# A change to a kernel

A Trainium2 kernel in Tile. Each change is traced through the code before it is run; then its result is given, and at the end why.

## The inputs

From the reference program:

~~~python
D_MODEL = 1024
BATCH = 1
SEQ = 512
DEPTH = 2
GRID_W = 64
CTX_LEN = 256
EPS = 1e-6
F32 = jnp.float32
MIX_WIDTH = D_MODEL
GROUP_W = MIX_WIDTH // 4
A_WIDTH = GROUP_W
A_HD = 64
A_HEADS = A_WIDTH // A_HD
MLP_CHUNK = 128
B_WIDTH = GROUP_W
B_HD = 64
B_HEADS = B_WIDTH // B_HD
GATE_RANK = 16
GATE_TEMP = 16.0
GLA_CHUNK = 64
C_WIDTH = GROUP_W
S5_IN = 16
S5_GROUPS = C_WIDTH // S5_IN
S5_STATE = 64
DT_MIN = 1e-3
DT_MAX = 1e-1
D_WIDTH = GROUP_W
MLA_HEADS = 4
MLA_NOPE = 64
MLA_ROPE = 32
MLA_V = D_WIDTH // MLA_HEADS
MLA_Q_RANK = 224
MLA_KV_RANK = 96
ROPE_BASE = 10000.0
Q_BLOCK = 128
D_FF = 2816
CONV_W = 3
A_COLS = 2 * A_WIDTH
B_COLS = 4 * B_WIDTH + 2 * GATE_RANK
C_COLS = C_WIDTH
D_COLS = MLA_Q_RANK + MLA_KV_RANK + MLA_ROPE
IN_COLS = A_COLS + B_COLS + C_COLS + D_COLS
SPLITS = (A_COLS, A_COLS + B_COLS, A_COLS + B_COLS + C_COLS)
kernel_name = "hybrid_headgroup_diffusion_block"
~~~

The reference program's inputs, by name, type and shape:

~~~text
x: float32 [1, 512, 1024]
c: float32 [1, 1024]
ctx: float32 [1, 256, 1024]
c_ctx: float32 [1024]
w_mod: float32 [2, 1024, 6144]
b_mod: float32 [2, 6144]
g_pre_mix: float32 [2, 1024]
g_post_mix: float32 [2, 1024]
g_pre_ffn: float32 [2, 1024]
g_post_ffn: float32 [2, 1024]
w_in: float32 [2, 1024, 2176]
sgu_norm: float32 [2, 4, 64]
sgu_w: float32 [2, 4, 128, 128]
sgu_b: float32 [2, 4, 128]
gla_w_gate: float32 [2, 2, 16, 256]
gla_b_gate: float32 [2, 2, 256]
gla_norm: float32 [2, 4, 64]
s5_a_re: float32 [2, 2, 16, 64]
s5_a_im: float32 [2, 2, 16, 64]
s5_log_dt: float32 [2, 2, 16]
s5_b_re: float32 [2, 2, 16, 64, 16]
s5_b_im: float32 [2, 2, 16, 64, 16]
s5_c_re: float32 [2, 2, 16, 16, 64]
s5_c_im: float32 [2, 2, 16, 16, 64]
s5_d: float32 [2, 16, 16]
s5_w_glu: float32 [2, 256, 256]
s5_b_glu: float32 [2, 256]
mla_q_norm: float32 [2, 224]
mla_w_uq: float32 [2, 224, 384]
mla_kv_norm: float32 [2, 96]
mla_w_ukv: float32 [2, 96, 512]
w_out: float32 [2, 1024, 1024]
ffn_w_up: float32 [2, 1024, 5632]
ffn_conv_w: float32 [2, 3, 5632]
ffn_conv_b: float32 [2, 5632]
ffn_w_down: float32 [2, 2816, 1024]
~~~

## The kernel

This version passes the check below. Parts that the changes do not touch are left out, as marked.

~~~python
from contextlib import nullcontext
from types import SimpleNamespace
import numpy as np
import concourse.bass as bass
import concourse.tile as tile
from concourse import mybir
F32 = mybir.dt.float32
F32R = mybir.dt.float32r
I32 = mybir.dt.int32
U8 = mybir.dt.uint8
AF = mybir.ActivationFunctionType
ALU = mybir.AluOpType
AX = mybir.AxisListType
PSUM = bass.MemoryType.PSUM
L = 2
D = 1024
NX, NCX = 512, 256
T = NX + NCX
KT = D // 128
FF = 2816
MFF = FF // 128
EPS = 1e-6
CHUNKS = [6, 6, 6, 4]
NCH = T // 8
KDVE = 5
PB = 3
AHD = 0
AHO = 0
KORDER = [0, 5, 1, 2, 6, 3, 4, 7]
WIN_U = ["cq", "q", "k", "vb", "r", "c", "ck", "ua", "va"]
def _offsets(sizes):
    off, o = {}, 0
    for n, s in sizes:
        off[n] = (o, s)
        o += s
    return off, o
COLS, NCOLS = _offsets([
# ... lines 38 to 41 left out
SM, NSM = _offsets([
# ... lines 43 to 46 left out
CST, NCST = _offsets([("ident", 128), ("m2", 64), ("rope", 512), ("pk", 128)])
# ... lines 48 to 65 left out
WU, NW = w_units()
TAG_BUFS = {"pg": 2, "pb2": 1, "pb1": 2, "px2": 1, "pc1": 2, "pd2": 1, "pe2": 1, "pe1": 2, "pd1": 2, "pf": 6, "pn": 2, "pn4": 1, "pm": 3}
class Net:
    def __init__(self, tc, a):
        self.tc, self.nc, self.a = tc, tc.nc, a
        self.uid = 0
        self.nsplit, self.lo_pool = 0, True
        self.psd = {}
        self.gate = None
    def pool(self, name, bufs=1, space=None, side=None):
        kw = {} if space is None else {"space": space}
        if side:
            kw["side"] = side
        return self.tc.tile_pool(name=name, bufs=bufs, reuse_waits="tile", **kw)
    def t(self, pool, shape, tag, dt=F32, bufs=None):
        self.uid += 1
        bufs = bufs or TAG_BUFS.get(tag)
        kw = {} if bufs is None else {"bufs": bufs}
        return pool.tile(list(shape), dt, tag=tag, name=f"{tag}_{self.uid}", **kw)
    def col(self, l, name, j=0):
        o = COLS[name][0] + j
        return self.cols[l][:, o:o + 1]
    def load_sm(self, l, name, tile_ap, rows=(0, 128)):
        o, n = SM[name]
        self.nc.sync.dma_start(tile_ap, self.a["sm"][l, rows[0]:rows[1], o:o + n])
    def rsqrt(self, pool, src, n, scale, tag):
        nc = self.nc
        y = self.t(pool, [128, n], tag + "y")
        nc.vector.tensor_scalar(y[:], src, scale, EPS, op0=ALU.mult, op1=ALU.add)
        nc.gpsimd.tensor_tensor(y[:], y[:], self.mhalf[:, 0:1].to_broadcast([128, n]), op=ALU.pow)
        return y
    def bcast(self, out, colv):
        self.nc.tensor.matmul(out, colv.to_broadcast([128, 128]), self.ident, start=True, stop=True)
# ... lines 99 to 102 left out
        self.ident, self.m2 = cst[:, 0:128], cst[:, 128:192]
# ... lines 104 to 116 left out
    def load_w(self, l, key):
        o, nk, c = WU[key]
        raw = self.t(self.wp, [128, 2048], "raw", bufs=2)
        with self.behind(self.gate):
            self.nc.sync.dma_start(raw[:, :nk * c], self.a["w"][l, :, o:o + nk * c])
        return raw[:, :nk * c].rearrange("p (k c) -> p k c", k=nk)
    def split(self, src, n, ahead=0):
        with self.tc.high_priority(ahead) if ahead else nullcontext():
            return self.split_(src, n)
    def split_(self, src, n):
        nc = self.nc
        hi = self.t(self.wp, [128, 1024], "whi", F32R, bufs=3)
# ... lines 129 to 139 left out
    def mm3(self, out, pairs):
        n = len(pairs)
        for i, ((lh, ll), (rh, rl)) in enumerate(pairs):
            self.nc.tensor.matmul(out, lh, rh, start=i == 0, stop=False)
            self.nc.tensor.matmul(out, lh, rl, start=False, stop=False)
            self.nc.tensor.matmul(out, ll, rh, start=False, stop=i == n - 1)
    def gemm_fm(self, wv, nk, rhs, px, pc, groups):
        for g in groups:
            out = px[:, g * 256:(g + 1) * 256] if g < 2 else pc
            self.mm3(out, [((wv[0][:, k, :], wv[1][:, k, :]), rhs(k, g)) for k in range(nk)])
    def hrhs(self, k, g):
        return self.hh[g][:, k, :], self.hl[g][:, k, :]
    def mod_tile(self, l, m, after=None, pool1=False):
        nc = self.nc
        raw = self.t(self.wp, [128, D], "rawm", bufs=2)
        nc.sync.dma_start(raw[:], self.a["wmod"][l, m])
        with self.behind(after):
            self.mod_dot(l, raw[:], m, 0)
            if not pool1:
                self.mod_dot(l, raw[:], m, 1)
        if pool1:
            self.mod_dot_pool(l, raw[:], m, 1)
    def mod_tile_pool(self, l, m):
        raw, prod = (self.t(self.wp, [128, D], "rawm", bufs=2) for _ in range(2))
        with self.behind(self.gate):
            self.nc.sync.dma_start(raw[:], self.a["wmod"][l, m])
        for w, out in ((0, prod), (1, raw)):
            with self.behind(self.last_table):
                self.nc.gpsimd.tensor_tensor(out[:], raw[:], self.silu[:, w, :], op=ALU.mult)
            self.nc.scalar.activation(out[:], out[:], AF.Copy, accum_out=self.modacc[l][:, w, m:m + 1])
    def behind(self, after):
        return self.tc.issue_after(after.ins) if after is not None else nullcontext()
    def mod_dot(self, l, wt, m, w):
        junk = self.t(self.wp, [128, D], "junk", mybir.dt.bfloat16, bufs=1)
        self.nc.vector.scalar_tensor_tensor(junk[:], wt, 1.0, self.silu[:, w, :], op0=ALU.mult, op1=ALU.mult,
                                            accum_out=self.modacc[l][:, w, m:m + 1])
    def mod_dot_pool(self, l, wt, m, w):
        self.nc.gpsimd.tensor_tensor(wt, wt, self.silu[:, w, :], op=ALU.mult)
        self.nc.scalar.activation(wt, wt, AF.Copy, accum_out=self.modacc[l][:, w, m:m + 1])
    def mod_part(self, l, p, k0=0, k1=8, which=(0, 1)):
        nc = self.nc
        for w in which:
            v = self.modacc[l][:, w, p * 8 + k0:p * 8 + k1]
            nc.vector.tensor_tensor(v, v, self.cols[l][:, p * 8 + k0:p * 8 + k1], op=ALU.add)
            if p in (1, 4):
                g = COLS["gpm" if p == 1 else "gpf"][0]
                nc.vector.scalar_tensor_tensor(v, v, 1.0, self.cols[l][:, g + k0:g + k1], op0=ALU.add, op1=ALU.mult)
            if p in (2, 5):
                g = COLS["gqm" if p == 2 else "gqf"][0]
                nc.vector.tensor_tensor(v, v, self.cols[l][:, g + k0:g + k1], op=ALU.mult)
    def modc(self, l, part, k, g):
        return self.modacc[l][:, 1 if g == 2 else 0, part * 8 + k:part * 8 + k + 1]
    def feature_rstd(self, pool, psp, ptag, width, pv):
        nc = self.nc
        ps = self.t(psp, [128, width], ptag)
# ... lines 195 to 206 left out
    def pool_copy(self, pool, pb):
        sb = self.t(pool, [128, 256], "npb", bufs=2)
        self.nc.scalar.copy(sb[:], pb)
        return sb[:]
    def pre_norm(self, l, part, g, pv, pool, psp, ptag):
        self.modulate(l, part, g, pv, pool, self.feature_rstd(pool, psp, ptag, 512, pv))
    def modulate(self, l, part, g, pv, pool, pb):
# ... lines 214 to 216 left out
        for k in KORDER:
# ... lines 218 to 227 left out
            else:
                nc.vector.scalar_tensor_tensor(u[:], xk, sc, pb, op0=ALU.mult, op1=ALU.mult)
                nc.scalar.activation(hh, u[:], AF.Identity, bias=sh)
                nc.vector.scalar_tensor_tensor(hl, u[:], sh, hh.bitcast(F32), op0=ALU.add, op1=ALU.subtract)
    def new_h(self, g):
        self.hh[g] = self.t(self.hp, [128, KT, 256], f"hh{g}", F32R)
        self.hl[g] = self.t(self.hp, [128, KT, 256], f"hl{g}", F32R)
# ... lines 235 to 270 left out
        def tl(tag, shape=(128, n)):
            return self.t(p, shape, tag)
# ... lines 273 to 292 left out
        def at(ri, d, j, m=1):
            if d == 0:
                return pw[:, ri, 0, j:j + m, :]
            return pw[:, ri, 1, 8 - j - m + 1:8 - j + 1, :]
# ... lines 297 to 370 left out
            def ld(nm, tag):
                dst = tl(tag, (128, 16, 16))
                o = SM[nm][0] + d * 256
                with self.behind(self.gate):
                    nc.sync.dma_start(dst[:].rearrange("p a b -> p (a b)"), self.a["sm"][l, :, o:o + 256])
                return dst
# ... lines 377 to 402 left out
                def co(c):
                    return c[:, :, gs].rearrange("p j g -> p g j").unsqueeze(3).to_broadcast(sh)
# ... lines 405 to 422 left out
                def ce(c):
                    return c[:, d:d + 8, gs].rearrange("p j g -> p g j").unsqueeze(3).to_broadcast(sh2)
# ... lines 425 to 443 left out
    def mixer_c(self, l, uf, store, p, psp, p1, ctx_out):
# ... lines 445 to 447 left out
        tn = T if ctx_out else NX
# ... lines 449 to 455 left out
        U = self.t(p, [128, 16, NCH], "s5u")
# ... lines 457 to 462 left out
        V = self.t(p, [128, 1 + NCH, 32], "s5v")[:].rearrange("p k (r d g) -> p k r d g", r=2, d=2)
        nc.vector.memset(V[:, 0], 0.0)
        for d in range(2):
            for gh in range(2):
                E = self.t(p, [128, 8, 128], "s5e", bufs=2)
# ... lines 468 to 487 left out
        Q = self.t(p, [128, 2, 16, NCH], "s5a")[:].rearrange("p a b c -> p (a b c)")
        rev = lambda v: v.rearrange("p b (r c) -> p b r c", r=2)
        def step(src, dst, m, n):
            q = Q[:, :2 * n * 32].rearrange("p (j b c) -> p j b c", j=2, b=n)
            tt(q, lam[:, m - 1].unsqueeze(2).to_broadcast([128, 2, n, 32]),
               src.unsqueeze(1).to_broadcast([128, 2, n, 32]), op=ALU.mult)
            tt(dst, dst, q[:, 0], op=ALU.add)
            tt(rev(dst), rev(dst), rev(q[:, 1])[:, :, ::-1], op=ALU.add)
# ... lines 496 to 514 left out
        H = self.t(p, [128, 2, 16, NCH], "s5a")
# ... lines 516 to 526 left out
        Y = self.t(p, [128, 1 + NCH, 32], "s5v")[:, :64].rearrange("p a b -> p (a b)").rearrange(
            "p (t g o) -> p t g o", t=8, g=16)
        for g0 in range(0, 16, 4):
            G = self.t(p, [128, 2, 4, 128], "s5e", bufs=2)
            nc.sync.dma_start(G[:], ev["G"][:, :, g0:g0 + 4])
            TB = self.t(p, [128, 4, 128], "s5t", bufs=2)
# ... lines 533 to 561 left out
        for m in range(2):
# ... lines 563 to 571 left out
            store(m, th)
    def mixer_b(self, l, e, gl, pg, psp, ctx_out):
        nc = self.nc
        tt, ts, stt = nc.vector.tensor_tensor, nc.vector.tensor_scalar, nc.vector.scalar_tensor_tensor
        ni = 6 if ctx_out else 4
        tn = ni * 128
# ... lines 578 to 587 left out
        for hp in range(2):
# ... lines 589 to 690 left out
        tt(onv, onv, rs[:].unsqueeze(2).to_broadcast([128, 4 * ni, 64]), op=ALU.mult)
        yield
        rt = e.r
        hg = self.t(p, [128, 2], "bhg")
        o = COLS["gnb"][0]
        ts(hg[:], self.cols[l][:, o:o + 2], 0.5, None, op0=ALU.mult)
        for hp in range(2):
            th = self.t(pg, [128, 6, 4, 64], "bsc")[:].rearrange("p i h t -> p (i h t)")[:, :tn]
            nc.scalar.activation(th, rt[:, hp, :tn], AF.Tanh, scale=0.5)
            stt(rt[:, hp, :tn], th, 1.0, rt[:, hp, :tn], op0=ALU.add, op1=ALU.mult)
            ps = self.t(self.psp, [128, 1024], p2)
            for i in range(ni):
                nc.tensor.transpose(ps[:, i * 128:(i + 1) * 128],
                                    on[:, i, 2 * hp:2 * hp + 2, :].rearrange("p h v -> p (h v)"), self.ident)
            stt(rt[:, hp, :tn], ps[:, :tn], hg[:, hp:hp + 1], rt[:, hp, :tn], op0=ALU.mult, op1=ALU.mult)
    def mixer_a(self, l, ut, vt, wk, p, p2, ctx_out):
        nc = self.nc
        tt, stt = nc.vector.tensor_tensor, nc.vector.scalar_tensor_tensor
        ni = 6 if ctx_out else 4
        tn = ni * 128
        self.load_sm(l, "wsp", wk[:, :512])
        self.load_sm(l, "bsp", wk[:, 512:768])
# ... lines 713 to 722 left out
        vv = vt[:, :ni].rearrange("p i (h d) -> p (i h) d", d=64)
        tt(vv, vv, rs[:].unsqueeze(2).to_broadcast([128, 4 * ni, 64]), op=ALU.mult)
        for hp in range(2):
            ps = self.t(self.psp, [128, 1024], p2)
            for hr in range(2):
                h = 2 * hp + hr
                for i in range(ni):
                    nc.tensor.matmul(ps[hr * 64:hr * 64 + 64, i * 128:(i + 1) * 128], vt[:, i, h * 64:h * 64 + 64],
                                     ws[:, h, :], start=True, stop=True)
            stt(tm[:, :tn].rearrange("p (i t) -> p i t", t=128), ps[:, :tn].rearrange("p (i t) -> p i t", t=128), self.col(l, "gna", hp),
                bs[:, hp, :].unsqueeze(1).to_broadcast([128, ni, 128]), op0=ALU.mult, op1=ALU.add)
            tt(ut[:, hp, :tn], tm[:, :tn], ut[:, hp, :tn], op=ALU.mult)
    def h_slot(self, tag, dt=F32):
        v = self.t(self.hp, [128, KT, 256], tag, F32R)
        v = v[:].rearrange("p k t -> p (k t)")
        self.h_rest = v[:, 2 * T:].bitcast(F32)
        v = v[:, :2 * T].rearrange("p (a t) -> p a t", a=2)
        return v if dt == F32R else v.bitcast(dt)
    def turn(self, w):
        pools = self.psd[w]
        pools.append(pools.pop(0))
        pool, tag = pools[-1]
        return self.t(pool, [128, 512 * w], tag)
    def latent_norms(self, l, cq, ck, p, p2, p1, ctx_out):
        nc = self.nc
        ts, stt = nc.vector.tensor_scalar, nc.vector.scalar_tensor_tensor
        tn = T if ctx_out else NX
        nq = tn // 128
        ps = self.t(self.psp, [128, 512], p1)
        for o, src, rows, n in ((6, ck, 96, T), (0, cq[:, 0], 128, tn), (12, cq[:, 1], 96, tn)):
            for t0 in range(0, n, NX):
                w = min(NX, n - t0)
                q = self.t(p, [128, NX], "wg")
                nc.scalar.activation(q[:rows, :w], src[:rows, t0:t0 + w], AF.Square)
                for j in range(w // 128):
                    c = o + t0 // 128 + j
                    nc.tensor.matmul(ps[:, c:c + 1], q[:rows, j * 128:(j + 1) * 128], self.ones[:rows, 0:1],
                                     start=True, stop=True)
        ms = self.t(p, [128, 12], "dms")
        nc.vector.memset(ms[:], 1.0)
        ts(ms[:, :nq], ps[:, :nq], 1.0 / 224, None, op0=ALU.mult)
        stt(ms[:, :nq], ps[:, 12:12 + nq], 1.0 / 224, ms[:, :nq], op0=ALU.mult, op1=ALU.add)
        ts(ms[:, 6:12], ps[:, 6:12], 1.0 / 96, None, op0=ALU.mult)
        rs = self.rsqrt(p, ms[:], 12, 1.0, "dr")
        for which, srcs in ((1, [(ck, 96, "kvn", 0)]),
                            (0, [(cq[:, 0], 128, "qn", 0), (cq[:, 1], 96, "qn", 1)])):
            n = T if which else tn
            pb = self.t(self.psp, [128, 1024], p2)
            for j in range(n // 128):
                self.bcast(pb[:, j * 128:(j + 1) * 128], rs[:, which * 6 + j:which * 6 + j + 1])
            for src, rows, cn, cj in srcs:
                stt(src[:rows, :n], src[:rows, :n], self.col(l, cn, cj)[:rows], pb[:rows, :n],
                    op0=ALU.mult, op1=ALU.mult)
    def mixer_d(self, l, cq, ck, store, p, pg, ctx_out):
        nc = self.nc
        tt, ts, stt = nc.vector.tensor_tensor, nc.vector.tensor_scalar, nc.vector.scalar_tensor_tensor
        tn = T if ctx_out else NX
        segs = ((0, 512), (512, 256))
        qsegs = segs if ctx_out else segs[:1]
        o = CST["rope"][0]
        cst = self.t(p, [128, NCST - NC0], "dcst")
        nc.sync.dma_start(cst[:], self.a["cst"][:, NC0:])
        rope, pk = cst[:, :512], cst[:, 512:]
        wk = self.t(pg, [128, NX], "wg")
        self.load_sm(l, "wukv", wk[:96], rows=(0, 96))
        wq = self.t(p, [128, 2, 512], "dwq")
        self.load_sm(l, "wuq", wq[:].rearrange("p a b -> p (a b)"))
        nq = tn // 128
        r0, r1 = slice(64, 96), slice(96, 128)
        ph = {"pr": self.h_slot("hl1"), "pt": self.h_slot("hl2")}
        tmp = self.h_rest
        def rotate(dst, ps):
            tt(dst[r0, :NX], ps[r0, :NX], rope[r0], op=ALU.mult)
            tt(tmp[r0], ps[r1, :NX], rope[r1], op=ALU.mult)
            tt(dst[r0, :NX], dst[r0, :NX], tmp[r0], op=ALU.add)
        kr = self.t(pg, [128, T], "brs")
        ps = self.turn(2)
        for t0, tw in segs:
            nc.tensor.matmul(ps[:, t0:t0 + tw], pk[96:128, :], ck[96:128, t0:t0 + tw], start=True, stop=True)
        rotate(kr, ps)
        nc.scalar.copy(kr[r0, NX:], ps[r0, NX:T])
        V = self.t(p, [128, 6, 256], "dv")
        for i in range(0, 6, 4):
            n = min(4, 6 - i)
            ps = self.turn(2)
            for j in range(n):
                nc.tensor.matmul(ps[:, j * 256:(j + 1) * 256], ck[:96, (i + j) * 128:(i + j + 1) * 128],
                                 wk[:96, 256:512], start=True, stop=True)
            nc.scalar.copy(V[:, i:i + n].rearrange("p i c -> p (i c)"), ps[:, :n * 256])
        scale = float(96 ** -0.5)
        qh2, ql2, kh2, kl2 = (self.h_slot(x, F32R) for x in ("hh0", "hh1", "hh2", "hl0"))
        def project(h):
            hr = h % 2
            ps = self.turn(2)
            for t0, tw in segs:
                nc.tensor.matmul(ps[:64, t0:t0 + tw], wk[:96, h * 64:h * 64 + 64], ck[:96, t0:t0 + tw],
                                 start=True, stop=True)
            nc.scalar.activation(kh2[:64, hr], ps[:64, :T], AF.Copy)
            tt(kl2[:64, hr], ps[:64, :T], kh2[:64, hr].bitcast(F32), op=ALU.subtract)
            if h < 2:
                nc.scalar.activation(kh2[r0, hr], kr[r0], AF.Copy)
                tt(kl2[r0, hr], kr[r0], kh2[r0, hr].bitcast(F32), op=ALU.subtract)
            f = self.t(p, [128, T], "df")
            ps = self.turn(2)
            hs = slice(h * 128, (h + 1) * 128)
            for t0, tw in qsegs:
                for j, r in ((0, 128), (1, 96)):
                    nc.tensor.matmul(ps[:, t0:t0 + tw], wq[:r, j, hs], cq[:r, j, t0:t0 + tw],
                                     start=j == 0, stop=j == 1)
            nc.scalar.copy(f[:64, :tn], ps[:64, :tn])
            rotate(f, ps)
            if ctx_out:
                nc.scalar.copy(f[r0, NX:], ps[r0, NX:T])
            nc.scalar.activation(qh2[:96, hr, :tn], f[:96, :tn], AF.Copy, scale=scale)
            stt(ql2[:96, hr, :tn], f[:96, :tn], scale, qh2[:96, hr, :tn].bitcast(F32), op0=ALU.mult, op1=ALU.subtract)
        it = 0
        ot = {}
        def attend(h, qt):
            hp, hr, i = h // 2, h % 2, it % 2
            qs = slice(qt * 128, (qt + 1) * 128)
            kg = (0, 1, 2) if qt < 4 else (2,)
            k0 = kg[0] * 256
            nk = len(kg) * 256
            ps = self.turn(2)
            for g in kg:
                gs = slice(g * 256, (g + 1) * 256)
                self.mm3(ps[:, g * 256 - k0:g * 256 - k0 + 256],
                         [((qh2[:96, hr, qs], ql2[:96, hr, qs]), (kh2[:96, hr, gs], kl2[:96, hr, gs]))])
            mx = self.t(p, [128, 3], "dmx", bufs=4)
            nc.vector.tensor_reduce(mx[:, 0:1], ps[:, :nk], axis=AX.X, op=ALU.max, negate=True)
            pr, pp = (self.t(self.pe, [128, T], x, bufs=PB)[:] if self.pe else ph[x][:, i] for x in ("pr", "pt"))
            nc.scalar.activation(pr[:, :nk], ps[:, :nk], AF.Exp, bias=mx[:, 0:1],
                                 accum_out=mx[:, 1:2])
            nc.vector.reciprocal(mx[:, 2:3], mx[:, 1:2])
            for a, b in ((0, 384), (384, 768)) if nk == 768 else ((0, 256),):
                pt = self.turn(1)
                for j in range(a, b, 128):
                    nc.tensor.transpose(pt[:, j - a:j - a + 128], pr[:, j:j + 128], self.ident)
                if a:
                    nc.vector.tensor_copy(pp[:, a:b], pt[:, :b - a])
                else:
                    nc.scalar.copy(pp[:, a:b], pt[:, :b - a])
            po = pt[:, 384:448]
            for j in range(nk // 128):
                nc.tensor.matmul(po, pp[:, j * 128:(j + 1) * 128], V[:, k0 // 128 + j, h * 64:h * 64 + 64],
                                 start=j == 0, stop=j == nk // 128 - 1)
            return ts(ot[hp][:, qt, hr * 64:hr * 64 + 64], po, mx[:, 2:3], None, op0=ALU.mult)
        for h in range(2):
            project(h)
        for h in range(4):
            hp = h // 2
            if h % 2 == 0:
                ot[hp] = self.t(p, [128, 6, 128], "dot")
            for qt in range(nq):
                last = attend(h, qt)
                it += 1
            if h == 0:
                yield
            if h < 2:
                project(h + 2)
            if h % 2:
                ps = self.turn(2)
                for qt in range(nq):
                    nc.tensor.transpose(ps[:, qt * 128:(qt + 1) * 128], ot[hp][:, qt], self.ident)
                mix = self.t(p, [128, T], "df")
                nc.scalar.copy(mix[:, :tn], ps[:, :tn])
                store(hp, mix)
    def conv(self, l, j, px, pc, pool, tag):
        nc = self.nc
        n = T if pc is not None else NX
        z = self.t(pool, [128, T], tag)
        w0, w1, w2, b = (self.col(l, x, j) for x in ("cw0", "cw1", "cw2", "cb"))
        for p, o, m in ((px, 0, NX), (pc, NX, NCX))[:2 if pc is not None else 1]:
            nc.scalar.activation(z[:, o:o + m], p[:, :m], AF.Identity, bias=b, scale=w1)
            for w, d, s in ((w0, 1, 0), (w2, 0, 1)):
                self.last = nc.vector.scalar_tensor_tensor(z[:, o + d:o + d + m - 1], p[:, s:s + m - 1], w,
                                               z[:, o + d:o + d + m - 1], op0=ALU.mult, op1=ALU.add)
        return z
    def ffn_up(self, l, m, groups, fp, psp):
        nc = self.nc
        ctx = 2 in groups
        n = T if ctx else NX
        raw = self.load_w(l, ("up", m))
        pc2 = self.t(psp, [128, 2, 256], "pf") if ctx else None
        zz = []
        for half in range(2):
            wv = self.split(raw[:, :, half * 128:half * 128 + 128], 1024)
            px = self.t(psp, [128, 512], "pf")
            pc = pc2[:, half, :] if ctx else None
            self.gemm_fm(wv, KT, self.hrhs, px, pc, groups)
            zz.append(self.conv(l, m + half * MFF, px, pc, fp, f"z{half}"))
# ... lines 914 to 916 left out
        gt = self.t(fp, [128, 2, T], "g", F32R, bufs=8)
        nc.scalar.activation(gt[:, 0, :n], zg[:, :n], AF.Copy)
        nc.vector.tensor_tensor(gt[:, 1, :n], zg[:, :n], gt[:, 0, :n].bitcast(F32), op=ALU.subtract)
        return gt
    def ffn_down(self, l, c, gts, passes, y, psp, done):
        nc = self.nc
        nk = CHUNKS[c]
        for groups in passes:
            for j in range(4):
                raw = self.load_w(l, ("down", c, j))
                for half in range(2):
# ... lines 928 to 934 left out
                    if 2 in groups:
                        segs.append((512, 256, (2,)))
                    for t0, tw, gg in segs:
                        ps = self.t(psp, [128, 512], "pf")
                        for g in gg:
                            o = g * 256 - t0
                            gs = slice(g * 256, g * 256 + 256)
                            self.mm3(ps[:, o:o + 256],
                                     [((wv[0][:, k, :], wv[1][:, k, :]), (gts[k][:, 0, gs], gts[k][:, 1, gs]))
                                      for k in range(nk)])
                        if c == 0:
                            nc.scalar.copy(y[:, m, t0:t0 + tw], ps[:, :tw])
                        else:
                            nc.vector.tensor_tensor(y[:, m, t0:t0 + tw], y[:, m, t0:t0 + tw], ps[:, :tw], op=ALU.add)
            for g in groups:
                done(g)
    def load_x(self, pool, src, n, bufs=8, js=range(4)):
        xs = []
        for j in js:
            x = self.t(pool, [128, 2, T], "g", bufs=bufs)
            self.nc.sync.dma_start(x[:, :, :n], src[:, 2 * j:2 * j + 2, :n])
            xs.append(x)
        return xs
    def xview(self, xs, g):
        return lambda i: xs[i][:, :, g * 256:g * 256 + 256]
    def run(self, out):
        from contextlib import ExitStack
# ... lines 962 to 965 left out
        self.hp = es.enter_context(self.pool("h"))
        dr = es.enter_context(tc.tile_pool(name="dram", bufs=1, space=bass.MemoryType.DRAM))
        self.hh, self.hl = {}, {}
        self.load_consts(cp)
        self.silu = self.t(cp, [128, 2, D], "silu")
# ... lines 971 to 973 left out
        xd = self.t(dr, [128, KT, T], "dx")
        md = self.t(dr, [128, KT, T], "dmixr")
        psls, tabs = self.pool("psb", space=PSUM), self.pool("tab0", side="right")
        self.psp = psls.__enter__()
        tables = self.s5_tables(0, tabs.__enter__(), self.psp, "pb1")
        next(tables)
        with self.pool("start") as sp, self.pool("ps0", space=PSUM, side="right") as psp:
            ct = self.t(sp, [128, KT, 2], "ct")
            nc.sync.dma_start(ct[:], a["ct"])
            cc = self.t(self.wp, [128, 2048], "raw", bufs=2)
            nc.sync.dma_start(cc[0:1, :], a["cc"].rearrange("w k -> (w k)").unsqueeze(0))
            on1 = self.t(sp, [1, 128], "on1")
            nc.vector.memset(on1[:], 1.0)
            nc.scalar.activation(ct[:], ct[:], AF.Silu)
            pm = [self.t(psp, [128, 512], "pm") for _ in range(3)]
            for k in range(KT):
                wm = self.t(sp, [128, 1536], "wm", bufs=4)
                ld = nc.sync.dma_start(wm[:], a["wmod0"][k])
                for j in range(3):
                    mm = nc.tensor.matmul(pm[j][0:2, :], ct[:, k, :], wm[:, j * 512:(j + 1) * 512],
                                          start=k == 0, stop=k == KT - 1)
            xg, wd = [], {}
            with self.behind(ld):
                for g in range(3):
                    x = self.t(sp, [128, KT, 256], "xg", bufs=3)
                    ld = nc.sync.dma_start(x[:], a["xt"][:, :, g * 256:g * 256 + 256])
                    xg.append(x)
                    for m in range(12, 16) if g == 0 else ():
                        wd[m] = self.t(sp, [128, D], "wd", bufs=4)[:]
                        nc.sync.dma_start(wd[m], a["wmod"][0, m])
                    if g == 0:
                        raw0 = self.load_w(0, ("in", "c"))
            self.gate = ld
            sl = self.silu[:].rearrange("p w k -> p (w k)")
            for j in range(4):
# ... lines 1009 to 1011 left out
                nc.scalar.activation(sl[:, j * 512:(j + 1) * 512], ps, AF.Silu)
            pt = self.t(psp, [128, 512], "pm")
            for j in range(3):
                row = self.t(sp, [2, 512], "row", bufs=1)
                nc.scalar.copy(row[:], pm[j][0:2, :])
                for i in range(4):
                    o = 8 * j + 2 * i
                    nc.tensor.transpose(pt[:, o:o + 2], row[:, i * 128:(i + 1) * 128], self.ident[:2, :2])
            nc.vector.tensor_copy(self.modacc[0][:, :, 0:12], pt[:, :24].rearrange("p (m w) -> p w m", w=2))
            for g in range(3):
                x = xg[g]
                pb = self.feature_rstd(sp, *((self.psp, "pb2", 1024) if g % 2 else (psp, "pn4", 512)),
                                       lambda i: x[:, 2 * i:2 * i + 2, :])
                for k in range(KT):
                    nc.vector.tensor_tensor(x[:, k, :], x[:, k, :], pb, op=ALU.mult)
# ... lines 1027 to 1031 left out
            for g in range(3):
                self.new_h(g)
                for k in range(KT):
                    xk = xg[g][:, k, :]
                    sh, sc = self.modc(0, 0, k, g), self.modc(0, 1, k, g)
                    hh, hl = self.hh[g][:, k, :], self.hl[g][:, k, :]
                    e = nc.gpsimd if k % 2 else nc.vector
                    e.tensor_scalar(xk, xk, sc, sh, op0=ALU.mult, op1=ALU.add)
                    nc.scalar.activation(hh, xk, AF.Copy)
                    nc.vector.tensor_tensor(hl, xk, hh.bitcast(F32), op=ALU.subtract)
        xsrc = a["xt"]
        for l in range(L):
            self.lo_pool = True
            ctx = l < L - 1
            G = (0, 1, 2) if ctx else (0, 1)
            tn = T if ctx else NX
            self.mixers(l, ctx, md, (psls, tabs, raw0, tables) if l == 0 else None)
            self.lo_pool = True
            with self.pool("f") as fp, self.pool("psf", space=PSUM) as psp:
                xs = self.load_x(fp, xsrc, tn)
                with self.pool("y1") as yp:
                    y = self.t(yp, [128, KT, T], "y")
                    for g in G:
                        gs = slice(g * 256, g * 256 + 256)
                        self.new_h(g)
                        for k in range(0, KT, 2):
                            ks = slice(k, k + 2)
                            mt = self.t(yp, [128, 2, 256], "mixt", bufs=2)
                            nc.sync.dma_start(mt[:], md[:, ks, gs])
                            nc.scalar.activation(self.hh[g][:, ks], mt[:], AF.Copy)
                            nc.vector.tensor_tensor(self.hl[g][:, ks], mt[:], self.hh[g][:, ks].bitcast(F32),
                                                    op=ALU.subtract)
                    for groups in ((0, 1), (2,)) if ctx else ((0,), (1,)):
                        for j in range(4):
                            raw = self.load_w(l, ("out", j))
                            for half in range(2):
                                m = 2 * j + half
                                wv = self.split(raw[:, :, half * 128:half * 128 + 128], 1024, AHO)
                                for g in groups:
                                    ps = self.t(psp, [128, 512], "pf")
                                    self.mm3(ps[:, :256], [((wv[0][:, k, :], wv[1][:, k, :]), self.hrhs(k, g))
                                                           for k in range(KT)])
                                    nc.scalar.copy(y[:, m, g * 256:g * 256 + 256], ps[:, :256])
                        for g in groups:
                            yv = lambda i, g=g: y[:, 2 * i:2 * i + 2, g * 256:g * 256 + 256]
                            self.post_norm(l, 2, g, yv, self.xview(xs, g), fp, psp, "pn")
                            self.pre_norm(l, 3, g, self.xview(xs, g), fp, psp, "pn")
                for j in range(4):
                    nc.sync.dma_start(xd[:, 2 * j:2 * j + 2, :tn], xs[j][:, :, :tn])
                if ctx:
                    with self.pool("tab1") as tp:
                        for _ in self.s5_tables(1, tp, psp, "pn"):
                            pass
                with self.pool("y2") as yp:
                    y = self.t(yp, [128, KT, T], "y")
                    m = 0
                    pend = None
                    todo = [(l, 40 + i) for i in range(8)] + [(l + 1, i) for i in range(48)] if ctx else []
                    for c in range(4):
                        gts = []
                        for i in range(CHUNKS[c]):
                            gts.append(self.ffn_up(l, m, G, fp, psp))
                            if ctx:
                                for _ in range(3):
                                    if todo:
                                        self.mod_tile(*todo.pop(0), after=self.last)
                            m += 1
                            if i == 0 and pend:
                                self.ffn_down(l, pend[0], pend[1], [G], y, psp, lambda g: None)
                        pend = (c, gts)
                    if ctx:
                        self.mod_part(l, 5)
                        for p in range(6):
                            self.mod_part(l + 1, p)
                    xs = self.load_x(fp, xd, tn)
                    def done(g):
                        yv = lambda i: y[:, 2 * i:2 * i + 2, g * 256:g * 256 + 256]
                        xv = self.xview(xs, g)
                        self.post_norm(l, 5, g, yv, xv, fp, psp, "pn")
                        gs = slice(g * 256, g * 256 + 256)
                        for j in range(4):
                            if ctx:
                                nc.sync.dma_start(xd[:, 2 * j:2 * j + 2, gs], xs[j][:, :, gs])
                            else:
                                nc.sync.dma_start(out[:, 2 * j:2 * j + 2, gs], xs[j][:, :, gs])
                        if ctx:
                            self.pre_norm(l + 1, 0, g, xv, fp, psp, "pn")
                    self.ffn_down(l, pend[0], pend[1], [(g,) for g in G], y, psp, done)
            xsrc = xd
        es.close()
    def mixers(self, l, ctx, md, early=None):
        nc = self.nc
        G = (0, 1, 2) if ctx else (0, 1)
        G3 = (0, 1, 2)
        tn = T if ctx else NX
        mps = self.pool("mp")
        mp = mps.__enter__()
        cq = self.t(mp, [128, 2, T], "cq")
        ck = self.t(mp, [128, T], "ck")
        def fm(wv, groups):
            px = pc = None
            if 0 in groups:
                px = self.t(self.psg, [128, 512], "pg")
                self.gemm_fm(wv, KT, self.hrhs, px, None, [g for g in groups if g < 2])
            if 2 in groups:
                pc = self.t(self.psg, [128, 512], "pg")
                self.gemm_fm(wv, KT, self.hrhs, None, pc[:, :256], [2])
            return px, pc
        def half(raw, i):
            return self.split(raw[:, :, i * 128:i * 128 + 128], 1024)
        def evac(dst, px, pc, rows=slice(0, 128), func=AF.Copy):
            nc.scalar.activation(dst[:, :NX], px[rows], func)
            if pc is not None:
                nc.scalar.activation(dst[:, NX:], pc[rows, :256], func)
        def tmajor(name, groups, sink):
            raw = self.load_w(l, ("in", name))
            wvs = [self.split(raw[:, 4 * q:4 * q + 4, :], 1024) for q in range(2)]
            for g in groups:
                ps = self.t(self.psg, [128, 512], "pg")
                for j in range(2):
                    js = slice(j * 128, j * 128 + 128)
                    self.mm3(ps[:, j * 256:j * 256 + 256],
                             [((self.hh[g][:, k, js], self.hl[g][:, k, js]),
                               (wvs[k // 4][0][:, k % 4, :], wvs[k // 4][1][:, k % 4, :])) for k in range(KT)])
                sink(g, ps)
        def store(o, k, mix):
            nc.sync.dma_start(md[:, o + k, :tn], mix[:, :tn])
        psls, tabs, raw, tables = early or (self.pool("psb", space=PSUM), None, None, None)
        if not early:
            self.psp = psls.__enter__()
        pcs = self.pool("pcp", space=PSUM, side="right")
        pcp = pcs.__enter__()
        psgs = self.pool("psg", space=PSUM)
        self.psg = psgs.__enter__()
        mxs = self.pool("mx")
        px_ = mxs.__enter__()
        env = SimpleNamespace()
        def heads(n, x, groups):
            w = 256 * len(groups)
            raw = self.load_w(l, ("in", n))
            for hp in range(2):
                px, pc = fm(half(raw, hp), groups)
                for hr in range(2):
                    rs = slice(hr * 64, hr * 64 + 64)
                    evac(x[rs, 2 * hp + hr], px, pc, rs)
                    nc.sync.dma_start(x[64 - hr * 64:128 - hr * 64, 2 * hp + hr, :w], x[rs, 2 * hp + hr, :w])
        with self.pool("mc") as pm:
            uf = self.t(pm, [128, 1 + NCH, 32], "s5v")[:, :48, :].rearrange("p a b -> p (a b)").rearrange(
# ... lines 1180 to 1184 left out
            if tables:
                next(tables, None)
            self.mixer_c(l, uf, lambda k, t: store(4, k, t), pm, pcp, "pc1", ctx)
            x12 = self.t(px_, [128, 4, T], "x12")
            x6 = self.t(px_, [128, 1536], "x6")
# ... lines 1190 to 1192 left out
            for i in range(2):
                px, pc = fm(half(raw, i), G)
                evac(ut[:, i], px, pc, func=AF.Gelu_apprx_tanh)
            tmajor("va", G, lambda g, ps: nc.scalar.activation(
                va[:, 2 * g:2 * g + 2].rearrange("p i c -> p (i c)"), ps[:], AF.Gelu_apprx_tanh))
            self.mixer_a(l, ut, va, x6, px_, "pb2", ctx)
            for k in range(2):
                store(0, k, ut[:, k])
            raw = self.load_w(l, ("in", "cq"))
            for i in range(2):
                px, pc = fm(half(raw, i), G3 if i else G)
                evac(cq[:, i], px, pc)
            raw = self.load_w(l, ("in", "ck"))
            px, pc = fm(half(raw, 0), G3)
            evac(ck, px, pc)
            if tabs:
                tabs.__exit__(None, None, None)
            mgs = self.pool("mg", side="right")
            pg = mgs.__enter__()
            self.latent_norms(l, cq, ck, pg, "pb2", "pb1", ctx)
            b = self.mixer_b(l, env, cq[:, 1], pg, ("pb2", "pb1"), ctx)
            next(b)
            env.q = self.t(px_, [128, 4, T], "x12")
            heads("q", env.q, G)
            next(b)
            env.v = vb = self.t(px_, [128, 6, 256], "x6")
            tmajor("vb", G3, lambda g, ps: nc.scalar.copy(
                vb[:, 2 * g:2 * g + 2].rearrange("p i c -> p (i c)"), ps[:]))
        pcs.__exit__(None, None, None)
        with self.pool("mb") as env.p:
            env.k = self.t(env.p, [128, 4, T], "bk")
            env.r = rt = self.t(env.p, [128, 2, T], "rt")
            heads("k", env.k, G3)
            next(b)
            raw = self.load_w(l, ("in", "r"))
            for hp in range(2):
                px, pc = fm(half(raw, hp), G)
                evac(rt[:, hp], px, pc)
            next(b, None)
            for k in range(2):
                store(2, k, rt[:, k])
            psgs.__exit__(None, None, None)
            self.pe = None
            psds = self.pool("psd", space=PSUM, side="right")
            mds = self.pool("md", side="right")
            pd, psd = mds.__enter__(), psds.__enter__()
            self.psd = {2: [(psd, "pd2")], 1: [(psd, "pd1")]}
            d = self.mixer_d(l, cq, ck, lambda k, t: store(6, k, t), pd, pg, ctx)
            next(d)
        psls.__exit__(None, None, None)
        with self.pool("pse", space=PSUM) as pse, self.pool("me") as self.pe:
            self.psd = {2: [(pse, "pe2"), (psd, "pd2")], 1: [(pse, "pe1"), (psd, "pd1")]}
            next(d, None)
            if l == 0:
                for m in range(16, 40):
                    self.mod_tile_pool(0, m)
                for q in range(2, 5):
                    self.mod_part(0, q)
        psds.__exit__(None, None, None)
        mds.__exit__(None, None, None)
        mgs.__exit__(None, None, None)
        mxs.__exit__(None, None, None)
        mps.__exit__(None, None, None)
def lay_out(i):
    f = {k: np.asarray(v, dtype=np.float32) for k, v in i.items()}
    def kt(w):
        return w.reshape(-1, 128, w.shape[1]).transpose(1, 0, 2)
    def colv(v, n):
        v = np.asarray(v).reshape(-1)
        if v.size < n * 128:
            v = np.concatenate([v, np.zeros(n * 128 - v.size, np.float32)])
        return v.reshape(n, 128).T
    out = {}
    xt = np.concatenate([f["x"][0], f["ctx"][0]], 0).T
    out["xt"] = np.ascontiguousarray(xt.reshape(KT, 128, T).transpose(1, 0, 2))
    out["cc"] = np.ascontiguousarray(np.stack([f["c"][0], f["c_ctx"]]))
    out["ct"] = np.ascontiguousarray(out["cc"].reshape(2, KT, 128).transpose(2, 1, 0))
    out["wmod0"] = np.ascontiguousarray(f["w_mod"][0][:, :1536].reshape(KT, 128, 1536))
    out["wmod"] = np.ascontiguousarray(f["w_mod"].transpose(0, 2, 1).reshape(L, 48, 128, D))
    w = np.zeros((L, 128, NW), np.float32)
    sm = np.zeros((L, 128, NSM), np.float32)
    cl = np.zeros((L, 128, NCOLS), np.float32)
    win_cols = {"ua": np.arange(0, 256), "va": np.arange(256, 512), "q": np.arange(512, 768),
                "k": np.arange(768, 1024), "vb": np.arange(1024, 1280), "r": np.arange(1280, 1536),
                "c": np.arange(1568, 1824),
                "cq": np.concatenate([np.arange(1824, 2048), np.arange(1536, 1568)]),
                "ck": np.arange(2048, 2176)}
    perm = np.concatenate([np.arange(64, 96), 64 + np.arange(32).reshape(2, 2, 8)[:, ::-1].reshape(-1)])
    for l in range(L):
        def put(key, arr):
            o, nk, c = WU[key]
            w[l, :, o:o + nk * c] = kt(arr).reshape(128, nk * c)
# ... lines 1285 to 1296 left out
        def pc(name, v):
            o, n = COLS[name]
            cl[l, :, o:o + n] = colv(v, n)
# ... lines 1300 to 1307 left out
        def ps(name, v, r0=0):
            o, n = SM[name]
            v = np.asarray(v).reshape(v.shape[0], -1)
            sm[l, r0:r0 + v.shape[0], o:o + v.shape[1]] = v
# ... lines 1312 to 1323 left out
        def dup(v):
            return np.concatenate([v, v], 0)
# ... lines 1326 to 1341 left out
def constants():
    c = np.zeros((128, NCST), np.float32)
    def put(name, v, r0=0):
        o, n = CST[name]
        v = np.asarray(v, np.float32)
        c[r0:r0 + v.shape[0], o:o + v.shape[1]] = v
    put("ident", np.eye(128))
    s, t = np.arange(128)[:, None] % 64, np.arange(64)[None, :]
    put("m2", np.where(s < t, 1.0, np.where(s == t, 2.0, 0.0)))
    nf = 8
    inv = np.float32(10000.0) ** (-np.arange(nf, dtype=np.float32) / np.float32(nf))
    pos = np.stack([np.arange(NX) // 64, np.arange(NX) % 64]).astype(np.float32)
    ang = (pos[:, None, :] * inv[None, :, None]).astype(np.float32)
    cos, sin = np.cos(ang.astype(np.float64)), np.sin(ang.astype(np.float64))
# ... lines 1356 to 1364 left out
def kernel(**inputs):
# ... lines 1366 to 1369 left out
    aps = {k: nc.dram_tensor(k, v.shape, mybir.dt.from_np(v.dtype), kind="ExternalInput").ap()
           for k, v in arrays.items()}
    out = nc.dram_tensor("out_0_dram", (128, KT, NX), F32, kind="ExternalOutput").ap()
# ... lines 1373 to 1378 left out
~~~

## The check

Each version is built for the chip and then run in the instruction-level simulator with its race detector on. The run must end, and the outputs must be finite and agree with the reference within bounds. A version can fail by a data race, a semaphore race, a deadlock, NaN or inf, wrong values, a read of memory that it has not written, or a refusal by the build. The simulator fills memory that was never written with NaN and refuses most reads of bytes that still belong to an earlier tile. Tile gives a tile its slot at its first write; tiles of one tag take their slots in the order in which the code first writes them, while other ready work may be reordered; a deadlock over slots is found when the kernel is built.

## Change 1, to the kernel above

~~~diff
--- before.py
+++ after.py
@@ -789,7 +789,7 @@
         self.load_sm(l, "wuq", wq[:].rearrange("p a b -> p (a b)"))
         nq = tn // 128
         r0, r1 = slice(64, 96), slice(96, 128)
-        ph = {"pr": self.h_slot("hl1"), "pt": self.h_slot("hl2")}
+        ph = {"pr": self.h_slot("hh1"), "pt": self.h_slot("hl1")}
         tmp = self.h_rest
         def rotate(dst, ps):
             tt(dst[r0, :NX], ps[r0, :NX], rope[r0], op=ALU.mult)
@@ -810,9 +810,11 @@
                                  wk[:96, 256:512], start=True, stop=True)
             nc.scalar.copy(V[:, i:i + n].rearrange("p i c -> p (i c)"), ps[:, :n * 256])
         scale = float(96 ** -0.5)
-        qh2, ql2, kh2, kl2 = (self.h_slot(x, F32R) for x in ("hh0", "hh1", "hh2", "hl0"))
+        qs2 = [[self.h_slot(x, F32R) for x in ("hh0", "hl0")]] * 2
+        kh2, kl2 = (self.h_slot(x, F32R) for x in ("hh2", "hl2"))
         def project(h):
             hr = h % 2
+            qh2, ql2 = qs2[h // 2]
             ps = self.turn(2)
             for t0, tw in segs:
                 nc.tensor.matmul(ps[:64, t0:t0 + tw], wk[:96, h * 64:h * 64 + 64], ck[:96, t0:t0 + tw],
@@ -844,6 +846,7 @@
             k0 = kg[0] * 256
             nk = len(kg) * 256
             ps = self.turn(2)
+            qh2, ql2 = qs2[hp]
             for g in kg:
                 gs = slice(g * 256, (g + 1) * 256)
                 self.mm3(ps[:, g * 256 - k0:g * 256 - k0 + 256],
@@ -867,26 +870,41 @@
                 nc.tensor.matmul(po, pp[:, j * 128:(j + 1) * 128], V[:, k0 // 128 + j, h * 64:h * 64 + 64],
                                  start=j == 0, stop=j == nk // 128 - 1)
             return ts(ot[hp][:, qt, hr * 64:hr * 64 + 64], po, mx[:, 2:3], None, op0=ALU.mult)
+        def heads(h):
+            nonlocal it
+            for qt in range(nq):
+                attend(h, qt)
+                it += 1
+        def finish(hp):
+            ps = self.turn(2)
+            for qt in range(nq):
+                nc.tensor.transpose(ps[:, qt * 128:(qt + 1) * 128], ot[hp][:, qt], self.ident)
+            for g in range(2):
+                gs = slice(g * 256, g * 256 + 256)
+                self.parts(g, slice(6 + hp, 7 + hp), ps[:, gs].unsqueeze(1))
+            if ctx_out:
+                mix = self.t(p, [128, T], "df")
+                nc.scalar.copy(mix[:, NX:], ps[:, NX:T])
+                store(hp, mix, NX)
         for h in range(2):
             project(h)
-        for h in range(4):
-            hp = h // 2
-            if h % 2 == 0:
-                ot[hp] = self.t(p, [128, 6, 128], "dot")
-            for qt in range(nq):
-                last = attend(h, qt)
-                it += 1
-            if h == 0:
-                yield
-            if h < 2:
-                project(h + 2)
-            if h % 2:
-                ps = self.turn(2)
-                for qt in range(nq):
-                    nc.tensor.transpose(ps[:, qt * 128:(qt + 1) * 128], ot[hp][:, qt], self.ident)
-                mix = self.t(p, [128, T], "df")
-                nc.scalar.copy(mix[:, :tn], ps[:, :tn])
-                store(hp, mix)
+        ot[0] = self.t(p, [128, 6, 128], "dot")
+        heads(0)
+        yield
+        qs2[1] = [self.t(self.pe, [128, 2, T], x, F32R) for x in ("pq", "pl")]
+        project(2)
+        heads(1)
+        for g in range(2):
+            self.new_h(g)
+        project(3)
+        finish(0)
+        ot[1] = self.t(self.pe, [128, 6, 128], "dot")
+        for h in (2, 3):
+            heads(h)
+        finish(1)
+    def parts(self, g, ks, src):
+        self.nc.scalar.activation(self.hh[g][:, ks], src, AF.Copy)
+        self.nc.vector.tensor_tensor(self.hl[g][:, ks], src, self.hh[g][:, ks].bitcast(F32), op=ALU.subtract)
     def conv(self, l, j, px, pc, pool, tag):
         nc = self.nc
         n = T if pc is not None else NX
@@ -1051,16 +1069,13 @@
                 xs = self.load_x(fp, xsrc, tn)
                 with self.pool("y1") as yp:
                     y = self.t(yp, [128, KT, T], "y")
-                    for g in G:
+                    for g in G[2:]:
                         gs = slice(g * 256, g * 256 + 256)
                         self.new_h(g)
                         for k in range(0, KT, 2):
-                            ks = slice(k, k + 2)
                             mt = self.t(yp, [128, 2, 256], "mixt", bufs=2)
-                            nc.sync.dma_start(mt[:], md[:, ks, gs])
-                            nc.scalar.activation(self.hh[g][:, ks], mt[:], AF.Copy)
-                            nc.vector.tensor_tensor(self.hl[g][:, ks], mt[:], self.hh[g][:, ks].bitcast(F32),
-                                                    op=ALU.subtract)
+                            nc.sync.dma_start(mt[:], md[:, k:k + 2, gs])
+                            self.parts(g, slice(k, k + 2), mt[:])
                     for groups in ((0, 1), (2,)) if ctx else ((0,), (1,)):
                         for j in range(4):
                             raw = self.load_w(l, ("out", j))
@@ -1154,8 +1169,8 @@
                              [((self.hh[g][:, k, js], self.hl[g][:, k, js]),
                                (wvs[k // 4][0][:, k % 4, :], wvs[k // 4][1][:, k % 4, :])) for k in range(KT)])
                 sink(g, ps)
-        def store(o, k, mix):
-            nc.sync.dma_start(md[:, o + k, :tn], mix[:, :tn])
+        def store(o, k, mix, t0=0):
+            nc.sync.dma_start(md[:, o + k, t0:tn], mix[:, t0:tn])
         psls, tabs, raw, tables = early or (self.pool("psb", space=PSUM), None, None, None)
         if not early:
             self.psp = psls.__enter__()
@@ -1237,12 +1252,18 @@
             mds = self.pool("md", side="right")
             pd, psd = mds.__enter__(), psds.__enter__()
             self.psd = {2: [(psd, "pd2")], 1: [(psd, "pd1")]}
-            d = self.mixer_d(l, cq, ck, lambda k, t: store(6, k, t), pd, pg, ctx)
+            d = self.mixer_d(l, cq, ck, lambda k, t, t0: store(6, k, t, t0), pd, pg, ctx)
             next(d)
+        mxs.__exit__(None, None, None)
         psls.__exit__(None, None, None)
         with self.pool("pse", space=PSUM) as pse, self.pool("me") as self.pe:
             self.psd = {2: [(pse, "pe2"), (psd, "pd2")], 1: [(pse, "pe1"), (psd, "pd1")]}
             next(d, None)
+            for k in range(0, 6, 2):
+                mt = self.t(self.pe, [128, 2, NX], "mix")
+                nc.sync.dma_start(mt[:], md[:, k:k + 2, :NX])
+                for g in range(2):
+                    self.parts(g, slice(k, k + 2), mt[:, :, g * 256:g * 256 + 256])
             if l == 0:
                 for m in range(16, 40):
                     self.mod_tile_pool(0, m)
@@ -1251,7 +1272,6 @@
         psds.__exit__(None, None, None)
         mds.__exit__(None, None, None)
         mgs.__exit__(None, None, None)
-        mxs.__exit__(None, None, None)
         mps.__exit__(None, None, None)
 def lay_out(i):
     f = {k: np.asarray(v, dtype=np.float32) for k, v in i.items()}
~~~

### Trace

**Step 1. The hunks, in order.**
1. `ph` moves from tags hl1/hl2 to hh1/hl1, so `tmp` becomes the tail of hl1.
2. The query parts become `qs2`, both entries on hh0/hl0. The key parts are on hh2/hl2.
3. `project` and `attend` fetch `qh2, ql2` from `qs2[h // 2]` and `qs2[hp]`.
4. The head loop is unrolled into `heads` and `finish`. `qs2[1]` uses new tiles pq/pl in pool me, `ot[1]` is in me, and `new_h(0)`/`new_h(1)` are called inside mixer_d. New method `parts`.
5. The output projection stages only `G[2:]` from md.
6. `store` gains `t0`.
7. `mxs.__exit__` moves before pool me. Three tiles "mix" are loaded from md and split.

**Step 2. The h tags in mixer_d.** There are six tags with one buffer each. The passing code held hl1, hl2, hh0, hh1, hh2, hl0; now hh1, hl1, hh0, hl0, hh2, hl2. Each is still taken exactly once. `self.h_rest` is set by every `h_slot` call, and `tmp = self.h_rest` is read directly after the hl1 call. It therefore covers hl1 elements 1536 to 2047, 512 fp32, and `tmp[r0]` is [32,512] against `ps[r1, :NX]`. The "pt" halves occupy elements 0 to 1535. No overlap.

**Step 3. Does `new_h(1)` take hl1 away from `tmp` too early?** Order in the generator: `heads(1)`, `new_h(0)`, `new_h(1)`, `project(3)`, `finish(0)`. `project(3)` calls `rotate(f, ps)`, which writes and reads `tmp` in the old hl1 tile after the new tile object exists. The slot passes at the first write, which is `self.parts(1, slice(6,7), ...)` in `finish(0)`, later in the code than project(3). The release of the old tile depends on all its accessors, project(3)'s rotation among them. project(3) itself needs nothing from the new tile, so no cycle arises.

**Step 4. The other old h tiles.** hh0/hl0 hold q for heads 0 and 1, last read by `heads(1)` through `qs2[0]`, before any `parts`. hh1 ("pr") is used only while `self.pe` is None, which is `heads(0)`, before the `yield`. hh2/hl2 hold the keys until `heads(3)`; the next writer is `new_h(2)` in y1 for l=0, after the mixers. Every new first write follows the last old access in program order.

**Step 5. Keys and queries by hand.**
- project(0) and project(1) write `qs2[0]` halves 0 and 1, and key rows 0:64 and 64:96.
- After the yield, `qs2[1]` is replaced. The `* 2` aliases the inner list, but assigning the outer index 1 leaves entry 0 intact.
- project(2) writes pq/pl half 0, rows 0:96, columns :tn, and key half 0 rows 0:64. Head 0 has finished reading that half in program order, and Tile orders the write after the reads. `heads(1)` uses half 1.
- project(3) writes half 1 after heads(1).
- attend(2) and attend(3) read `qs2[1]` with hr 0 and 1.

Rows 64:96 of the keys are written only for h<2, and the same halves are kept in hh2/hl2. Nothing unwritten is read. pq and pl are F32R like the slots they replace.

**Step 6. `it`, `ot` and names.** `it` is bound in mixer_d before the yield, `heads` declares it nonlocal, and `attend` reads it by closure. With `self.pe` set, `i` is unused. `ot[0]` is made before `heads(0)`, `ot[1]` before heads 2 and 3. The dropped `last` has no reader in the printed function.

**Step 7. `finish` operands.** For l=0 nq=6: six transposes fill ps columns 0:768 of a [128,1024] PSUM tile. For l=1 nq=4 fills 0:512. `parts` reads `ps[:, gs].unsqueeze(1)`, [128,1,256], for g=0 (0:256) and g=1 (256:512), both filled in either layer. Destination `hh[g][:, 6+hp:7+hp]` is [128,1,256]. ScalarE reads PSUM and writes SBUF; VectorE has one PSUM input and one SBUF input, within the rule of the Trainium skill's PSUM page that allows VectorE at most one PSUM tensor input. ScalarE and VectorE do share a bank here, which that page calls a collision if simultaneous. Tile serializes same-bank pairs of two engines within a tensor, and VectorE also needs ScalarE's hh result for the same g. Closed.

**Step 8. The context columns.** With ctx_out, `mix[:, NX:]` is written and `store(hp, mix, NX)` sends only `mix[:, 512:768]` to `md[:, 6+hp, 512:768]`. The lambda takes `k, t, t0`; the only mixer_d call passes three values. The other stores use t0=0. For l=0 y1 reads `md[:, k:k+2, 512:768]` for k = 0, 2, 4, 6: chunks 0 to 5 were stored to :tn and 6, 7 from 512. All written. For l=1 `G[2:]` is empty.

**Step 9. Coverage of hh[0], hh[1].** The "mix" loop: k=0 loads `md[:, 0:2, :512]` into [128,2,512] and splits [128,2,256] for g=0 and g=1; k=2 and k=4 likewise. With `finish` giving 6 and 7, all eight chunks exist before `hrhs(k, g)` reads them in y1. The md chunks 0 to 5 were stored earlier; md is a pool tile in DRAM, so the load is ordered after the stores. The single "mix" buffer makes the k=2 load follow the k=0 splits. Those splits are on ScalarE and VectorE and wait only for that load and for the h slots, so the sync queue drains.

**Step 10. The early exit of mx.** Left stack at that point, above the pools opened in `run`: mp, mx, with mb and mc already closed, so mx is on top; md and mg are on the right. What uses px_ afterwards? x12/`env.q` and x6/`env.v` belong to mixer_b, whose generator is exhausted by `next(b, None)`. mixer_d takes pd, pg, self.pe, cq and ck, the last two in mp. Lines 1190 to 1192 are left out, but the visible readers of `ut` and `va` end at `store(0, k, ut[:, k])`, and that DMA is a tracked accessor.

**Step 11. Space.** me now holds pr and pt 3×3072 each (18432), pq and pl 6144 each (12288), dot 3072, mix 4096: 37888 bytes. The visible mx is 12288 + 6144 = 18432, and old me on top made 36864. Growth is therefore 1024 at most over that stage. The passing code also held mx and mb together with md and mg open, mb being at least 12288 + 6144 and whatever mixer_b takes in `e.p`. The full total cannot be formed from the printed lines, and growth is small. PSUM pools are unchanged.

**Step 12. Weighing.** No unordered access, unwritten read or slot cycle was followed to a failure. The riskiest new access is project(3)'s use of `tmp` in old hl1 after `new_h(1)`; the first write of the new tile in `finish(0)`, placed after `project(3)`, closes it. Remaining doubt lies in the unseen lines and the unformed space total. The forecast is a pass.

Verdict before the run: it passes the check (chance of passing: 84 in 100).

### Result

The version passed the check.

## Why change 1 passed

A near version read memory that it had not written, or went out of bounds:

~~~text
RuntimeError: Attempt to read data for sbuf tensor pq_493_3656 (id: 337) accessed memory that's potentially conflicting with
  - x12_357_2270 (line 84, 
~~~

From that version to this one:

~~~diff
--- before.py
+++ after.py
@@ -811,9 +811,9 @@
             nc.scalar.copy(V[:, i:i + n].rearrange("p i c -> p (i c)"), ps[:, :n * 256])
         scale = float(96 ** -0.5)
-        qs2 = [self.h_slot(x, F32R) for x in ("hh0", "hl0")]
+        qs2 = [[self.h_slot(x, F32R) for x in ("hh0", "hl0")]] * 2
         kh2, kl2 = (self.h_slot(x, F32R) for x in ("hh2", "hl2"))
         def project(h):
             hr = h % 2
-            qh2, ql2 = qs2
+            qh2, ql2 = qs2[h // 2]
             ps = self.turn(2)
             for t0, tw in segs:
@@ -847,5 +847,5 @@
             nk = len(kg) * 256
             ps = self.turn(2)
-            qh2, ql2 = qs2
+            qh2, ql2 = qs2[hp]
             for g in kg:
                 gs = slice(g * 256, (g + 1) * 256)
@@ -886,5 +886,5 @@
                 mix = self.t(p, [128, T], "df")
                 nc.scalar.copy(mix[:, NX:], ps[:, NX:T])
-                store(hp, mix)
+                store(hp, mix, NX)
         for h in range(2):
             project(h)
@@ -892,5 +892,5 @@
         heads(0)
         yield
-        qs2 = [self.t(self.pe, [128, 2, T], x, F32R) for x in ("pq", "pl")]
+        qs2[1] = [self.t(self.pe, [128, 2, T], x, F32R) for x in ("pq", "pl")]
         project(2)
         heads(1)
@@ -1170,6 +1170,6 @@
                                (wvs[k // 4][0][:, k % 4, :], wvs[k // 4][1][:, k % 4, :])) for k in range(KT)])
                 sink(g, ps)
-        def store(o, k, mix):
-            nc.sync.dma_start(md[:, o + k, :tn], mix[:, :tn])
+        def store(o, k, mix, t0=0):
+            nc.sync.dma_start(md[:, o + k, t0:tn], mix[:, t0:tn])
         psls, tabs, raw, tables = early or (self.pool("psb", space=PSUM), None, None, None)
         if not early:
@@ -1253,5 +1253,5 @@
             pd, psd = mds.__enter__(), psds.__enter__()
             self.psd = {2: [(psd, "pd2")], 1: [(psd, "pd1")]}
-            d = self.mixer_d(l, cq, ck, lambda k, t: store(6, k, t), pd, pg, ctx)
+            d = self.mixer_d(l, cq, ck, lambda k, t, t0: store(6, k, t, t0), pd, pg, ctx)
             next(d)
         mxs.__exit__(None, None, None)
~~~

The easiest break is which query tiles head 1 reads. After the `yield` the code runs `project(2)`, `heads(1)`, then `project(3)`. `project(2)` fills only half 0 of pq and pl (`hr = h % 2`). Half 1 gets its first data from `project(3)`, which runs after `heads(1)`.

In the near version `qs2` was one pair, rebound after the `yield`. `attend` looks it up by closure when called, so head 1, with `hr` 1, read half 1 of pq before anything had been written there. Those bytes had been mx's: `mxs.__exit__` comes before the pool me opens, so pq can lie where x12 lay. The message names exactly that pair, a read of pq against x12. The rule comes from the message and the check's text: the simulator refuses most reads of a tile's bytes while they still belong to an earlier tile.

Here `qs2[1] = [...]` replaces only the outer entry, and `qh2, ql2 = qs2[hp]` gives head 1 (`hp` 0) the old hh0/hl0 pair that `project(1)` filled. Heads 2 and 3 get pq and pl after both halves are written.

The near version's `store(hp, mix)` would also have sent columns 0:512 of `mix`, which `finish` never writes. That is not run, since the earlier read stopped the run; `t0` = NX removes it.

On a chip. No chip run of this version is shown, and a pass in the simulator leaves that open.

The trace in hindsight. The forecast was right. Steps 4 and 5 decided it: step 4 has `heads(1)` read hh0/hl0 "through `qs2[0]`", and step 5 lists who writes each half of pq and pl and notes that assigning the outer index leaves entry 0 intact. That is the near version's fault, closed by the right lines. Step 8 closes the `store` range as well. The step 12 pick of `tmp` as riskiest was sound but not where the near version broke. Recounted: 37888 bytes for me, 18432 for the visible mx, 1024 growth. Steps 10 and 11 rested partly on left-out lines; the pass settles that the build found space and that no later use of mx's bytes was refused.

To carry over. When a helper picks its buffers through a closure variable that is swapped between calls, list for each later call which half of the new buffer is already written. A swap of such a variable made before the last user of the old buffer makes that user read unwritten bytes if its half of the new buffer is not yet written, unless the choice still gives it the old buffer, as keying by that user's index does here.
